# A change to a kernel

A Trainium2 kernel in Tile. Each change is traced through the code before it is run; then its result is given, and at the end why.

## The inputs

From the reference program:

~~~python
D_MODEL = 1024
BATCH = 1
SEQ = 256
DEPTH = 1
MEM_LEN = 256
DA_HEADS = 8
DA_DK = D_MODEL // (2 * DA_HEADS)
DA_DV = 2 * DA_DK
Q_BLOCK = 128
RET_HEADS = 4
RET_DV = D_MODEL // RET_HEADS
RET_DK = RET_DV // 2
RET_CHUNK = 128
MEM_HEADS = 4
MEM_DH = D_MODEL // MEM_HEADS
N_BRANCH = 3
BRANCH_W = D_MODEL
N_GROUPS = 4
EXPERTS_PER_GROUP = 4
N_EXPERTS = N_GROUPS * EXPERTS_PER_GROUP
EXPERT_TOPK = 2
D_FF_EXPERT = D_MODEL // 2
DEEPNORM_ALPHA = (2.0 * DEPTH) ** 0.25
DEEPNORM_BETA = (8.0 * DEPTH) ** -0.25
EPS = 1e-5
SPLIT_SIZES = (DA_HEADS * 2 * DA_DK, DA_HEADS * 2 * DA_DK, DA_HEADS * DA_DV,
               RET_HEADS * RET_DK, RET_HEADS * RET_DK, RET_HEADS * RET_DV, RET_HEADS * RET_DV,
               MEM_HEADS * MEM_DH, N_BRANCH * D_MODEL)
SPLIT_POINTS = tuple(int(v) for v in np.cumsum(SPLIT_SIZES)[:-1])
IN_WIDTH = int(sum(SPLIT_SIZES))
VALUE_SLOTS = (2, 5)
_first_inputs = first_inputs
_narrow_inputs = first_inputs
DEPTH_2 = 2
BLOCK = 128
def setup_inputs(seed=0):
    out = dict(first_inputs(seed))
    for name, value in second_inputs(seed + 1).items():
        if name != "x":
            out[name + "_2"] = value
    return out
def setup_inputs(seed=0):
    import zlib
    import numpy as np
    out = dict(_drawn_inputs(seed))
    spreads = {}
    factors = {}
    for name, (base, spread) in spreads.items():
        noise = np.random.default_rng([zlib.crc32(name.encode()), seed]).standard_normal(out[name].shape)
        drawn = base * np.exp(spread * noise) if base else spread * noise
        out[name] = __import__('jax').numpy.asarray(drawn.astype(out[name].dtype))
    for name, factor in factors.items():
        out[name] = (out[name] * factor).astype(out[name].dtype)
    return out
~~~

## The kernel

This version passes the check below. Parts that the changes do not touch are left out, as marked.

~~~python
import math
import numpy as np
import concourse.bass as bass
from concourse import mybir
F32 = mybir.dt.float32
F32R = mybir.dt.float32r
I32 = mybir.dt.int32
ALU = mybir.AluOpType
AF = mybir.ActivationFunctionType
AX = mybir.AxisListType.X
D = 1024
T = 256
KT = 8
# ... lines 14 to 16 left out
LAM_INIT = 0.8 - 0.6 * math.exp(-0.3 * 0)
BIG = 1e30
CAP = 128
N_RING = 8
N_HL = 4
N_B = 10
N_S = 9
COLS = {}
# ... lines 25 to 31 stand in the diff
ROWS = {n: i for i, n in enumerate(("ln1", "ln2", "n00", "n01", "n10", "n11", "sg"))}
SROW = {"b_r": (0, 20), "sink": (20, 28), "lam": (28, 284)}
def shape_tables():
    i = np.arange(128)
    ident = np.eye(128, dtype=np.float32)
    triu = (i[:, None] < i[None, :]).astype(np.float32)
    ones = np.ones((128, 128), np.float32)
    iota = np.broadcast_to(i[None, :], (128, 128)).astype(np.float32)
    dec = np.broadcast_to(8.0 - np.arange(8)[None, :], (128, 8)).astype(np.float32)
    basic = np.concatenate([ident, triu, ones, iota, dec], 1)
# ... lines 42 to 47 left out
    lg = np.log(1.0 - 2.0 ** (-5.0 - np.arange(4)))
# ... lines 49 to 52 left out
    for tt in range(2):
# ... lines 54 to 56 left out
    band = np.zeros((2, 128, 4, 256), np.float64)
# ... lines 58 to 63 left out
    band = band.transpose(1, 0, 2, 3).reshape(128, 2048).astype(np.float32)
    return {"t_basic": basic, "t_da": da, "t_ret": ret, "t_gqa": gqa, "t_band": band}
def layout(v):
    def feat(a, n):
        return np.asarray(a).reshape(n, 128).T
# ... lines 69 to 72 left out
    o["memT"] = xt(v["mem"])
    o["x"] = np.asarray(v["x"]).reshape(256, 1024)
    lg, lb = np.asarray(v["ln_g_2"]), np.asarray(v["ln_b_2"])
# ... lines 76 to 82 stand in the diff
    o["srow"] = np.concatenate([np.asarray(a).reshape(1, -1) for a in (
        v["b_rg"], v["b_re"], v["ev_sink_2"], v["da_lambda"])], 1)
    o["w_r1"] = np.concatenate([np.asarray(v["w_rg"])[0], np.asarray(v["w_re"])[0]], 1)
# ... lines 86 to 88 left out
    for n, name, shape in (
            ("w_in", "w_in", (1024, 10240)), ("w_mem_kv", "w_mem_kv", (1024, 2048)),
            ("w_branch", "w_branch", (3, 1024, 1024)), ("w_o", "w_o", (1024, 1024)),
            ("w1", "w1", (16, 1024, 512)), ("w3", "w3", (16, 1024, 512)), ("w2", "w2", (16, 512, 1024)),
            ("ada_w", "ada_w_2", (2, 1024, 6144)), ("ada_b", "ada_b_2", (2, 6144)),
            ("ev_w_in", "ev_w_in_2", (1024, 1280)), ("ev_pool_w", "ev_pool_w_2", (4, 128, 128)),
# ... lines 95 to 101 left out
def body(tc, I, out, stop=None):
    nc = tc.nc
    V, A, P, G = nc.vector, nc.scalar, nc.tensor, nc.gpsimd
    PS = bass.MemoryType.PSUM
    ring = tc.tile_pool(name="ring", bufs=N_RING)
    hlp = tc.tile_pool(name="hl", bufs=N_HL)
    con = tc.tile_pool(name="con", bufs=1)
    bp = tc.tile_pool(name="big", bufs=N_B)
    sp = tc.tile_pool(name="small", bufs=N_S)
    tp = tc.tile_pool(name="tiny", bufs=2)
    pp = tc.tile_pool(name="psum", bufs=2, space=PS)
    import contextlib
    with contextlib.ExitStack() as st:
        ring, hlp, con, bp, sp, tp, pp = [st.enter_context(p) for p in (ring, hlp, con, bp, sp, tp, pp)]
        def big(shape, dt=F32, name="b"):
            return bp.tile([128] + shape, dt, name=name, tag="B")
        def sm(shape, dt=F32, name="s"):
            return sp.tile([128] + shape, dt, name=name, tag="S")
        def tiny(shape, name, dt=F32, bufs=2):
            return tp.tile([128] + shape, dt, name=name, tag=name, bufs=bufs)
        def ps(shape, tag, dt=F32, parts=128):
            return pp.tile([parts] + shape, dt, name="ps_" + tag, tag=tag, bufs={"acc": 4, "y": 2, "m": 2}[tag])
# ... lines 124 to 127 left out
        def split(src, shape):
            h = hlp.tile([128] + shape, F32R, name="h", tag="h")
            l = hlp.tile([128] + shape, F32R, name="l", tag="l")
            A.copy(h, src)
            V.tensor_tensor(l, src, h.bitcast(F32), op=ALU.subtract)
            return h, l
        def mm3(o, ah, al, bh, bl, first, last):
            P.matmul(o, ah, bh, start=first, stop=False)
            P.matmul(o, ah, bl, start=False, stop=False)
            P.matmul(o, al, bh, start=False, stop=last)
        def dense_f_pair(raw, xh, xl, view=None):
            o = ps([2, 256], "acc")
# ... lines 140 to 152 left out
        def w_cols(w, c0, n=256):
            return w[:, c0:c0 + n].rearrange("(k p) n -> p k n", p=128)
        def dense_f(w, c0, n, xh, xl, evac):
# ... lines 156 to 194 stand in the diff
                b = ps([4, 128], "m")
                for j in range(4):
# ... lines 197 to 226 stand in the diff
        w_in = I["w_in"]
        def keep_f(dst, half=False):
            def ev(i, o):
                if i % 2:
                    A.copy(dst[:, 2 * i:2 * i + 2], o)
                else:
                    V.tensor_copy(dst[:, 2 * i:2 * i + 2], o)
            return ev
        def keep_t(dst):
            def ev(c, tt, o):
                if tt:
                    A.copy(dst[:, tt, c * 512:(c + 1) * 512], o)
                else:
                    V.tensor_copy(dst[:, tt, c * 512:(c + 1) * 512], o)
            return ev
        mk = big([8, 256], name="mk")
# ... lines 243 to 255 stand in the diff
        lp = con.tile([128, 2, 64], F32, name="lp")
        V.tensor_tensor(lp, lv[:, :, 0], lv[:, :, 1], op=ALU.mult)
        ls = con.tile([128, 2], F32, name="ls")
        V.tensor_reduce(ls, lp, op=ALU.add, axis=AX)
# ... lines 260 to 266 left out
        V.tensor_scalar(cth, cth, 0.5, 0.5, op0=ALU.mult, op1=ALU.add)
# ... lines 268 to 270 left out
        yh, yl = big([8, 256], F32R, "yh"), big([8, 256], F32R, "yl")
        sc = 256 ** -0.5
# ... lines 273 to 308 left out
        def gate_branch(n, yh, yl, first):
            for i in range(4):
                th = sm([2, 256], name="th")
                raw = ld(w_cols(w_in, 7168 + n * 1024 + i * 256), [8, 256])
                o = dense_f_pair(raw, xh, xl)
                for j in range(2):
                    f = n * 8 + 2 * i + j
                    A.activation(th[:, j], o[:, j], AF.Tanh, bias=hbg[:, f:f + 1], scale=0.5)
                raw = ld(w_cols(I["w_branch"][n], i * 256), [8, 256])
                o = dense_f_pair(raw, yh, yl)
                m = merged[:, 2 * i:2 * i + 2]
                if first:
                    V.scalar_tensor_tensor(m, th, 1.0, o, op0=ALU.add, op1=ALU.mult)
                else:
                    V.scalar_tensor_tensor(th, th, 1.0, o, op0=ALU.add, op1=ALU.mult)
                    V.tensor_tensor(m, m, th, op=ALU.add)
        gate_branch(2, yh, yl, True)
# ... lines 326 to 360 stand in the diff
            vh = slice(h * 128, (h + 1) * 128)
            P.matmul(o[:, 0], aT[:, 256:384], dv_[:, 0, vh], start=True, stop=True)
# ... lines 363 to 387 left out
        yh, yl = big([8, 256], F32R, "yh"), big([8, 256], F32R, "yl")
        for h in range(4):
# ... lines 390 to 414 left out
            for j in range(2):
                f = 2 * h + j
                A.activation(y[:, j], zt[:, j], AF.Identity, bias=col("gn_b")[:, f:f + 1], scale=col("gn_g")[:, f:f + 1])
            fs = slice(2 * h, 2 * h + 2)
            V.scalar_tensor_tensor(y, y, 0.5, rg[:, fs], op0=ALU.mult, op1=ALU.mult)
# ... lines 420 to 429 stand in the diff
                for kk in range(2):
                    raw = ld(I["ada_w"][l, kk * 512:(kk + 1) * 512, c0:c0 + 512]
                             .rearrange("(k p) n -> p k n", p=128), [4, 512])
                    for j in range(4):
# ... lines 434 to 452 stand in the diff
            A.activation(gh[:, fs], merged[:, fs], AF.Copy, scale=0.5)
            V.scalar_tensor_tensor(gl[:, fs], merged[:, fs], 0.5, gh[:, fs].bitcast(F32), op0=ALU.mult, op1=ALU.subtract)
# ... lines 455 to 469 stand in the diff
            mx = tiny([2], name + "m")
            V.tensor_reduce(mx, vals, op=ALU.max, axis=AX)
# ... lines 472 to 532 left out
        def route_top2(tT, wr):
            o = logits(tT, wr, 8)
            lg = tiny([2, 8], "lg2", bufs=1)
            V.tensor_copy(lg, o)
            o1, v1 = first_max(lg, 8, "t1")
            V.scalar_tensor_tensor(lg, o1, -BIG, lg, op0=ALU.mult, op1=ALU.add)
            o2, v2 = first_max(lg, 8, "t2")
            V.tensor_tensor(v2, v2, v1, op=ALU.subtract)
            e2 = tiny([2], "e2", bufs=1)
            A.activation(e2, v2, AF.Exp)
            den = tiny([2], "den", bufs=1)
            V.tensor_scalar(den, e2, 1.0, None, op0=ALU.add)
            V.reciprocal(den, den)
            V.tensor_tensor(e2, e2, den, op=ALU.mult)
            comb, mask = tiny([2, 8], "comb", bufs=1), tiny([2, 8], "mask", bufs=1)
            V.tensor_tensor(mask, o1, o2, op=ALU.add)
            V.tensor_tensor(o1, o1, bc(den, 8), op=ALU.mult)
# ... lines 550 to 556 stand in the diff
            P.matmul(rk[:, 1], ones, mask[:, 0], start=True, stop=False)
            P.matmul(rk[:, 1], triu, mask[:, 1], start=False, stop=True)
            P.matmul(rk[:, 2], ones, mask[:, 0], start=True, stop=False)
# ... lines 560 to 562 left out
            cnti = tiny([1], "cnti", I32, bufs=1)
            V.tensor_copy(cnti, cnt)
            pos = tiny([2, E], "pos", bufs=1)
# ... lines 566 to 573 stand in the diff
                    for w in (wg, wu):
                        for kk in range(2):
                            seq.append((w[e, kk * 512:(kk + 1) * 512, cs].rearrange("(k p) n -> p k n", p=128), [4, 512]))
                if i > 0:
                    e, c = units[i - 1]
                    for kk in range(2):
                        r0 = c * 512 + kk * 256
                        seq.append((wd[e, r0:r0 + 256, :].rearrange("(k p) n -> p k n", p=128), [2, 1024]))
            loaded = []
            def need(i):
# ... lines 584 to 627 stand in the diff
                for tt in range(2):
                    for j in range(2):
                        V.tensor_scalar(S[:, tt, j], iota, pos[:, tt, 2 * q + j:2 * q + j + 1], None, op0=ALU.is_equal)
# ... lines 631 to 656 left out
            def in_half(e, widx):
                o = ps([512], "acc")
                xg = pair[e]["xg"]
                for kk in range(2):
                    raw = need(widx + kk)
                    for g in range(2):
                        h, l = split(raw[:, 2 * g:2 * g + 2], [2, 512])
                        for j in range(2):
                            k = kk * 4 + g * 2 + j
                            mm3(o, xg[:, 0, k], xg[:, 1, k], h[:, j], l[:, j], k == 0, k == KT - 1)
                return o
            def down(i, hh, widx):
# ... lines 669 to 702 left out
                if e % 2:
                    for tt in range(2):
                        for hf in range(2):
                            hs = slice(hf * 512, (hf + 1) * 512)
                            b = ps([512], "m")
                            for n, (ee, i_) in enumerate(((e - 1, 0), (e - 1, 1), (e, 0), (e, 1))):
# ... lines 709 to 752 stand in the diff
            V.tensor_tensor(b1, col(bname), scm, op=ALU.mult)
# ... lines 754 to 792 stand in the diff
            raw = ring.tile([128, 8, 256], F32, name="w", tag="w")
            for b in range(2):
# ... lines 795 to 797 left out
        raw = ld(w_cols(ew, 1024), [8, 256])
        h, l = split(raw[:, :, 0:128], [8, 128])
        o = ps([256], "acc")
# ... lines 801 to 804 left out
        o = ps([2, 128], "acc")
        for tt in range(2):
            ts = slice(tt * 128, (tt + 1) * 128)
# ... lines 808 to 826 stand in the diff
                pr = slice(kv * 64, kv * 64 + 64)
                s = ps([2, 256], "y")
# ... lines 829 to 832 left out
                mx = tiny([2], "mx")
# ... lines 834 to 851 left out
                A.copy(pT, b)
                for n in range(2):
# ... lines 854 to 860 stand in the diff
                P.matmul(b, pt_[:, n, g * 128:(g + 1) * 128], band[:, n, g], start=n == 0, stop=n == 1)
            pl = sm([256], name="pl")
# ... lines 863 to 865 left out
            psc = col("pool_scale")[:, g:g + 1]
            A.activation(mixh[:, g], b, AF.Copy, scale=psc)
# ... lines 868 to 878 stand in the diff
            raw = ld(I["f_down"][i * 256:(i + 1) * 256, :].rearrange("(k p) n -> p k n", p=128), [2, 1024])
            for j in range(2):
                h, l = split(raw[:, j], [1024])
                for tt in range(2):
                    ts = slice(tt * 128, (tt + 1) * 128)
                    for hf in range(2):
                        hs = slice(hf * 512, (hf + 1) * 512)
                        mm3(yb[tt][hf], fh[:, j, ts], fl[:, j, ts], h[:, hs], l[:, hs],
                            i == 0 and j == 0, i == NP - 1 and j == 1)
        prev = None
        for i in range(NP):
# ... lines 890 to 893 left out
            raw = ld(w_cols(I["f_up"], i * 256), [8, 256])
# ... lines 895 to 897 left out
            A.copy(fh, sg)
            V.tensor_tensor(fl, sg, fh.bitcast(F32), op=ALU.subtract)
# ... lines 900 to 929 stand in the diff
            for tt in range(2):
                P.matmul(b[:, tt], vv[:, tt, g * 128:(g + 1) * 128], wsT[:, g], start=True, stop=True)
            s = sm([2, 128], name="sv")
            V.tensor_tensor(s, b, bsr[:, g, None, :].to_broadcast([128, 2, 128]), op=ALU.add)
            sf = s.rearrange("p a n -> p (a n)")
# ... lines 935 to 967 stand in the diff
    I = {n: nc.dram_tensor("in_%s_dram" % n, a.shape, mybir.dt.from_np(a.dtype), kind="ExternalInput").ap()
         for n, a in arrays.items()}
# ... lines 970 to 980 left out
~~~

## The check

Each version is built for the chip and then run in the instruction-level simulator with its race detector on. The run must end, and the outputs must be finite and agree with the reference within bounds. A version can fail by a data race, a semaphore race, a deadlock, NaN or inf, wrong values, a read of memory that it has not written, or a refusal by the build. The simulator fills memory that was never written with NaN and refuses most reads of bytes that still belong to an earlier tile. Tile gives a tile its slot at its first write; tiles of one tag take their slots in the order in which the code first writes them, while other ready work may be reordered; a deadlock over slots is found when the kernel is built. The race detector takes semaphore waits and drains, with what follows from them, as order. Queue order serves between TensorE's matmuls and transposes, except in the row-tile case below; on another engine it does not order a compute instruction's write after an earlier compute instruction's read, whatever the distance. It also counts as data races, when nothing orders them, two engines on one PSUM bank and 32-partition quadrant, reads included; two matmuls from different row tiles of one tiling mode into one bank and quadrant; and two Pool instructions in which different Q7 cores both read or both write the same 16 partitions, the cores being counted from each operand's start partition. A wait on an engine's compute instruction covers its earlier compute instructions. Most reads of SBUF or PSUM bytes last written under another tensor's name are refused, padding included.

## Change 1, to the kernel above

~~~diff
--- before.py
+++ after.py
@@ -25,7 +25,7 @@
 _n = 0
 for _name, _w in (("b_gate", 24), ("norm_g", 1), ("gn_g", 8), ("gn_b", 8), ("pool_scale", 4),
                   ("ln2_g", 8), ("ln2_b", 8), ("g00", 8), ("b00", 8), ("g01", 8), ("b01", 8),
-                  ("c", 8)):
+                  ("c", 8), ("ada_b", 96), ("ln1_g", 8), ("ln1_b", 8), ("g10", 8), ("b10", 8)):
     COLS[_name] = (_n, _n + _w)
     _n += _w
 N_COLS = _n
@@ -76,7 +76,8 @@
     o["cols"] = np.concatenate([
         feat(v["b_gate"], 24), feat(v["da_norm_g"], 1), feat(v["ret_gn_g"], 8), feat(v["ret_gn_b"], 8),
         feat(v["ev_pool_scale_2"], 4), feat(v["ln2_g"], 8), feat(v["ln2_b"], 8),
-        feat(lg[0, 0], 8), feat(lb[0, 0], 8), feat(lg[0, 1], 8), feat(lb[0, 1], 8), feat(v["c_2"], 8)], 1)
+        feat(lg[0, 0], 8), feat(lb[0, 0], 8), feat(lg[0, 1], 8), feat(lb[0, 1], 8), feat(v["c_2"], 8), feat(v["ada_b_2"], 96),
+        feat(v["ln1_g"], 8), feat(v["ln1_b"], 8), feat(lg[1, 0], 8), feat(lb[1, 0], 8)], 1)
     o["rows"] = np.concatenate([np.asarray(a).reshape(1, 1024) for a in (
         v["ln1_g"], v["ln1_b"], v["ln2_g"], v["ln2_b"], lg[0, 0], lb[0, 0], lg[0, 1], lb[0, 1],
         lg[1, 0], lb[1, 0], lg[1, 1], lb[1, 1], v["od_sg_ln_g_2"], v["od_sg_ln_b_2"])], 0).reshape(7, 2048)
@@ -156,39 +157,61 @@
             for i in range(n // 256):
                 raw = ld(w_cols(w, c0 + i * 256), [8, 256])
                 evac(i, dense_f_pair(raw, xh, xl))
-        def dense_t(w, c0, n, xh, xl, evac):
+        def dense_t(w, c0, n, xh, xl, evac, apart=()):
             for c in range(n // 512):
                 o = [ps([512], "acc"), ps([512], "acc")]
+                gr = []
+                def prod(tt, g):
+                    h, l = gr[g]
+                    ts = slice(tt * 128, (tt + 1) * 128)
+                    for j in range(2):
+                        k = g * 2 + j
+                        mm3(o[tt], xh[:, k, ts], xl[:, k, ts], h[:, j], l[:, j], k == 0, k == KT - 1)
                 for kk in range(2):
                     raw = ld(w[kk * 512:(kk + 1) * 512, c0 + c * 512:c0 + (c + 1) * 512]
                              .rearrange("(k p) n -> p k n", p=128), [4, 512])
                     for g in range(2):
-                        h, l = split(raw[:, 2 * g:2 * g + 2], [2, 512])
-                        for tt in range(2):
-                            for j in range(2):
-                                k = kk * 4 + g * 2 + j
-                                ts = slice(tt * 128, (tt + 1) * 128)
-                                mm3(o[tt], xh[:, k, ts], xl[:, k, ts], h[:, j], l[:, j], k == 0, k == KT - 1)
+                        gr.append(split(raw[:, 2 * g:2 * g + 2], [2, 512]))
+                        if c not in apart:
+                            prod(0, 2 * kk + g)
+                            prod(1, 2 * kk + g)
                 for tt in range(2):
+                    if c in apart:
+                        for g in range(4):
+                            prod(tt, g)
                     evac(c, tt, o[tt])
         def rsqrt(dst, src, shape):
             v = tiny(shape, "rs%d" % int(np.prod(shape)))
             V.tensor_scalar(v, src, EPS, None, op0=ALU.add)
             G.tensor_tensor(dst, v, mhalf[:, 0:1].to_broadcast([128] + shape) if len(shape) == 1
                             else mhalf[:, 0:1, None].to_broadcast([128] + shape), op=ALU.pow)
-        def ln_stats(t, tt):
-            s6 = tiny([2, 6], "ln6")
-            for i in range(2):
-                V.bn_stats(s6[:, i], t[:, tt, i * 512:(i + 1) * 512])
+        def ln_new():
+            return [tiny([2, 6], "ln6", bufs=4) for _ in range(2)]
+        def ln_part(s6, t, tt, hf):
+            V.bn_stats(s6[tt][:, hf], t[:, tt, hf * 512:(hf + 1) * 512])
+        def ln_norm(s6, t, tt):
             mv = tiny([2], "lnmv")
-            V.bn_aggr(mv, s6)
+            V.bn_aggr(mv, s6[tt])
             r = tiny([1], "lnr")
             rsqrt(r, mv[:, 1:2], [1])
-            return mv, r
+            nm = tiny([1], "lnm")
+            V.scalar_tensor_tensor(nm, mv[:, 0:1], -1.0, r, op0=ALU.mult, op1=ALU.mult)
+            V.tensor_scalar(t[:, tt, 0:512], t[:, tt, 0:512], mv[:, 0:1], r[:, 0:1], op0=ALU.subtract, op1=ALU.mult)
+            A.activation(t[:, tt, 512:1024], t[:, tt, 512:1024], AF.Identity, bias=nm, scale=r)
+        def ln_affine(t, tt, rows):
+            V.tensor_tensor(t[:, tt], t[:, tt], rows[:, 0], op=ALU.mult)
+            V.tensor_tensor(t[:, tt], t[:, tt], rows[:, 1], op=ALU.add)
+        def affine_feat(dst, b, s1, b1, k0):
+            for j in range(4):
+                k = k0 + j
+                if j % 2:
+                    A.activation(dst[:, j], b[:, j], AF.Identity, bias=b1[:, k:k + 1], scale=s1[:, k:k + 1])
+                else:
+                    V.tensor_scalar(dst[:, j], b[:, j], s1[:, k:k + 1], b1[:, k:k + 1], op0=ALU.mult, op1=ALU.add)
         def row_pair(name):
             t = big([2, 1024], name="rows")
             i = ROWS[name]
-            G.dma_start(t, I["rows"][i:i + 1].rearrange("o (a n) -> o a n", a=2).to_broadcast([128, 2, 1024]))
+            nc.sync.dma_start(t, I["rows"][i:i + 1].rearrange("o (a n) -> o a n", a=2).to_broadcast([128, 2, 1024]))
             return t
         def to_feat(src, tt, emit):
             for q in range(2):
@@ -197,30 +220,11 @@
                     k = q * 4 + j
                     P.transpose(b[:, j], src[:, tt, k * 128:(k + 1) * 128], ident)
                 emit(q * 4, b)
-        basic = con.tile([128, 520], F32, name="basic")
-        nc.sync.dma_start(basic, I["t_basic"])
-        ident, triu, ones = basic[:, 0:128], basic[:, 128:256], basic[:, 256:384]
-        iota, dec = basic[:, 384:512], basic[:, 512:520]
-        identr = con.tile([128, 128], F32R, name="identr")
-        V.tensor_copy(identr, ident)
-        cols = con.tile([128, N_COLS], F32, name="cols")
-        G.dma_start(cols, I["cols"])
-        srow = con.tile([128, 284], F32, name="srow")
-        G.dma_start(srow, I["srow"].to_broadcast([128, 284]))
-        mhalf = con.tile([128, 1], F32, name="mhalf")
-        V.memset(mhalf, -0.5)
-        def col(name):
-            a, b = COLS[name]
-            return cols[:, a:b]
-        hbg = con.tile([128, 24], F32, name="hbg")
-        V.tensor_scalar(hbg, col("b_gate"), 0.5, None, op0=ALU.mult)
-        ng = con.tile([128, 1], F32, name="ng")
-        V.tensor_scalar(ng, col("norm_g"), 1.0 - LAM_INIT, None, op0=ALU.mult)
-        def hl_of(src, sh=None, sl=None, shape=(8, 256)):
-            h = big(list(shape), F32R, "ah") if sh is None else sh
-            l = big(list(shape), F32R, "al") if sl is None else sl
-            A.copy(h, src)
-            V.tensor_tensor(l, src, h.bitcast(F32), op=ALU.subtract)
+        def hl_of(src):
+            h, l = big([8, 256], F32R, "ah"), big([8, 256], F32R, "al")
+            for k in range(0, 8, 2):
+                A.copy(h[:, k:k + 2], src[:, k:k + 2])
+                V.tensor_tensor(l[:, k:k + 2], src[:, k:k + 2], h[:, k:k + 2].bitcast(F32), op=ALU.subtract)
             return h, l
         mT = ld(I["memT"].rearrange("p (k t) -> p k t", k=8), [8, 256])
         mh, ml = hl_of(mT)
@@ -243,13 +247,36 @@
         dense_f(I["w_mem_kv"], 0, 1024, mh, ml, keep_f(mk))
         xT = ld(I["xT"].rearrange("p (k t) -> p k t", k=8), [8, 256])
         xh, xl = hl_of(xT)
+        basic = con.tile([128, 520], F32, name="basic")
+        nc.sync.dma_start(basic, I["t_basic"])
+        ident, triu, ones = basic[:, 0:128], basic[:, 128:256], basic[:, 256:384]
+        iota, dec = basic[:, 384:512], basic[:, 512:520]
+        identr = con.tile([128, 128], F32R, name="identr")
+        V.tensor_copy(identr, ident)
+        cols = con.tile([128, N_COLS], F32, name="cols")
+        nc.sync.dma_start(cols, I["cols"])
+        srow = con.tile([128, 284], F32, name="srow")
+        nc.sync.dma_start(srow, I["srow"].to_broadcast([128, 284]))
+        wr1 = con.tile([128, 8, 20], F32, name="wr1")
+        nc.sync.dma_start(wr1, I["w_r1"].rearrange("(k p) n -> p k n", p=128))
+        wr2 = con.tile([128, 8, 8], F32, name="wr2")
+        nc.sync.dma_start(wr2, I["w_r2"].rearrange("(k p) n -> p k n", p=128))
+        mhalf = con.tile([128, 1], F32, name="mhalf")
+        V.memset(mhalf, -0.5)
+        def col(name):
+            a, b = COLS[name]
+            return cols[:, a:b]
+        hbg = con.tile([128, 24], F32, name="hbg")
+        V.tensor_scalar(hbg, col("b_gate"), 0.5, None, op0=ALU.mult)
+        ng = con.tile([128, 1], F32, name="ng")
+        V.tensor_scalar(ng, col("norm_g"), 1.0 - LAM_INIT, None, op0=ALU.mult)
         mv = big([2, 1024], name="mv")
         dense_t(I["w_mem_kv"], 1024, 1024, mh, ml, keep_t(mv))
         mq = big([8, 256], name="mq")
         dense_f(w_in, 6144, 1024, xh, xl, keep_f(mq))
         tab = big([1920], name="tab")
-        G.dma_start(tab[:, 0:384], I["t_da"])
-        G.dma_start(tab[:, 384:1920], I["t_ret"])
+        nc.sync.dma_start(tab[:, 0:384], I["t_da"])
+        nc.sync.dma_start(tab[:, 384:1920], I["t_ret"])
         t_da = tab[:, 0:384]
         t_ret = tab[:, 384:1920].rearrange("p (h n) -> p h n", h=4)
         lv = srow[:, SROW["lam"][0]:SROW["lam"][1]].rearrange("p (a b n) -> p a b n", a=2, b=2)
@@ -326,35 +353,36 @@
         yh, yl = big([8, 256], F32R, "yh"), big([8, 256], F32R, "yl")
         sc = 64 ** -0.5
         for h in range(8):
-            s = sp.tile([128, 2, 384], F32, name="dS", tag="dS", bufs=1)
+            s = [sm([384], name="dS") for _ in range(2)]
             sl_ = -(2.0 ** (-(h + 1.0))) / sc
             for c in range(2):
                 pr = slice(c * 64, (c + 1) * 64)
                 sp_ = ps([384], "y")
                 P.matmul(sp_[:, 0:256], dq[pr, h, 128:256], dk[pr, h, :], start=True, stop=True)
                 P.matmul(sp_[:, 256:384], dq[pr, h, 0:128], dk[pr, h, 0:128], start=True, stop=True)
-                V.scalar_tensor_tensor(s[:, c], t_da, sl_, sp_, op0=ALU.mult, op1=ALU.add)
+                V.scalar_tensor_tensor(s[c], t_da, sl_, sp_, op0=ALU.mult, op1=ALU.add)
             mx = tiny([2, 2], "mx4")
-            V.tensor_reduce(mx[:, 0], s[:, :, 256:384], op=ALU.max, axis=AX)
-            V.tensor_reduce(mx[:, 1], s[:, :, 0:256], op=ALU.max, axis=AX)
+            for c in range(2):
+                V.tensor_reduce(mx[:, 0, c:c + 1], s[c][:, 256:384], op=ALU.max, axis=AX)
+                V.tensor_reduce(mx[:, 1, c:c + 1], s[c][:, 0:256], op=ALU.max, axis=AX)
             nb = tiny([2, 2], "nb4")
             V.tensor_scalar(nb, mx, -sc, None, op0=ALU.mult)
             su = tiny([2, 2], "su4")
             rng = (slice(256, 384), slice(0, 256))
             for tt in range(2):
                 for c in range(2):
-                    A.activation(s[:, c, rng[tt]], s[:, c, rng[tt]], AF.Exp, bias=nb[:, tt, c:c + 1], scale=sc,
+                    A.activation(s[c][:, rng[tt]], s[c][:, rng[tt]], AF.Exp, bias=nb[:, tt, c:c + 1], scale=sc,
                                  accum_out=su[:, tt, c:c + 1])
             r = tiny([2, 2], "r4")
             V.reciprocal(r, su)
             V.tensor_scalar(r[:, :, 1], r[:, :, 1], nlam[:, 0:1], None, op0=ALU.mult)
             for tt in range(2):
-                V.tensor_scalar(s[:, 1, rng[tt]], s[:, 1, rng[tt]], r[:, tt, 1:2], None, op0=ALU.mult)
-                V.scalar_tensor_tensor(s[:, 0, rng[tt]], s[:, 0, rng[tt]], r[:, tt, 0:1], s[:, 1, rng[tt]],
+                V.tensor_scalar(s[1][:, rng[tt]], s[1][:, rng[tt]], r[:, tt, 1:2], None, op0=ALU.mult)
+                V.scalar_tensor_tensor(s[0][:, rng[tt]], s[0][:, rng[tt]], r[:, tt, 0:1], s[1][:, rng[tt]],
                                        op0=ALU.mult, op1=ALU.add)
             at = ps([384], "m")
             for j in range(3):
-                P.transpose(at[:, j * 128:(j + 1) * 128], s[:, 0, j * 128:(j + 1) * 128], ident)
+                P.transpose(at[:, j * 128:(j + 1) * 128], s[0][:, j * 128:(j + 1) * 128], ident)
             aT = sm([384], name="aT")
             A.copy(aT, at)
             o = ps([2, 128], "m")
@@ -420,10 +448,12 @@
             A.copy(yh[:, fs], y)
             V.tensor_tensor(yl[:, fs], y, yh[:, fs].bitcast(F32), op=ALU.subtract)
         def ada(l, q, want):
+            one = 1.0 if q in (1, 2, 4, 5) else 0.0
             if want == "col":
                 dst = con.tile([128, 8], F32, name="ac%d%d" % (l, q))
             else:
                 dst = bp.tile([128, 1024], F32, name="ar%d%d" % (l, q), tag="B")
+                nc.sync.dma_start(dst, I["ada_b"][l:l + 1, q * 1024:(q + 1) * 1024].to_broadcast([128, 1024]))
             for c in range(2):
                 c0 = q * 1024 + c * 512
                 a = ps([512], "acc")
@@ -434,19 +464,28 @@
                         P.matmul(a[32 * j:32 * j + 32], cz[:, kk * 4 + j], raw[:, j], start=kk == 0, stop=kk == 1)
                 sb = sm([512], name="ada")
                 A.copy(sb, a)
-                G.dma_start(sb[1:2, :], I["ada_b"][l:l + 1, c0:c0 + 512])
                 b = ps([512], "acc")
                 if want == "col":
                     for j in range(4):
                         P.matmul(b[:, j:j + 1], sb[:, j * 128:(j + 1) * 128], ones[:, 0:1], start=True, stop=True)
-                    V.tensor_scalar(dst[:, c * 4:c * 4 + 4], b[:, 0:4], 1.0 if q in (1, 4) else 0.0, None, op0=ALU.add)
+                    k0 = (l * 6 + q) * 8 + c * 4
+                    V.scalar_tensor_tensor(dst[:, c * 4:c * 4 + 4], b[:, 0:4], one, col("ada_b")[:, k0:k0 + 4],
+                                           op0=ALU.add, op1=ALU.add)
                 else:
+                    cs = slice(c * 512, (c + 1) * 512)
                     P.matmul(b, ones, sb, start=True, stop=True)
-                    V.tensor_scalar(dst[:, c * 512:(c + 1) * 512], b, 0.0 if q in (0, 3) else 1.0, None, op0=ALU.add)
+                    V.scalar_tensor_tensor(dst[:, cs], b, one, dst[:, cs], op0=ALU.add, op1=ALU.add)
             return dst
-        gate_branch(1, yh, yl, False)
+        def ada_col(l, q, row):
+            b = ps([8], "acc")
+            for k in range(8):
+                P.matmul(b[:, k:k + 1], row[0:1, k * 128:(k + 1) * 128], ones[0:1, 0:1], start=True, stop=True)
+            dst = con.tile([128, 8], F32, name="acc%d%d" % (l, q))
+            V.tensor_copy(dst, b)
+            return dst
         sh_m0 = ada(0, 0, "col")
         sc_m0 = ada(0, 1, "col")
+        gate_branch(1, yh, yl, False)
         gh, gl = big([8, 256], F32R, "gh"), big([8, 256], F32R, "gl")
         for i in range(4):
             fs = slice(2 * i, 2 * i + 2)
@@ -455,15 +494,12 @@
         xr = big([2, 1024], name="xr")
         nc.sync.dma_start(xr, I["x"].rearrange("(a p) n -> p a n", p=128))
         rows = row_pair("ln1")
+        s6 = ln_new()
         def ev_o(c, tt, o):
             x_ = xr[:, tt, c * 512:(c + 1) * 512]
             V.scalar_tensor_tensor(x_, x_, ALPHA1, o, op0=ALU.mult, op1=ALU.add)
-        dense_t(I["w_o"], 0, 1024, gh, gl, ev_o)
-        def ln_full(t, tt, rows):
-            mv, r = ln_stats(t, tt)
-            V.tensor_scalar(t[:, tt], t[:, tt], mv[:, 0:1], r[:, 0:1], op0=ALU.subtract, op1=ALU.mult)
-            V.tensor_tensor(t[:, tt], t[:, tt], rows[:, 0], op=ALU.mult)
-            V.tensor_tensor(t[:, tt], t[:, tt], rows[:, 1], op=ALU.add)
+            ln_part(s6, xr, tt, c)
+        dense_t(I["w_o"], 0, 1024, gh, gl, ev_o, apart=(1,))
         def done(t):
             nc.sync.dma_start(out.rearrange("o (a p) n -> p (o a) n", p=128), t)
         def first_max(vals, n, name):
@@ -550,7 +586,7 @@
             V.tensor_tensor(o2, o2, bc(e2, 8), op=ALU.mult)
             V.tensor_tensor(comb, o1, o2, op=ALU.add)
             return comb, mask
-        def moe(name, th_, tl_, tT, comb, mask, acc, E, F, wg, wu, wd, out_row):
+        def moe(th_, tl_, tT, comb, mask, acc, E, F, wg, wu, wd, out_row, s6):
             NCH = F // 512
             rk = ps([3, E], "y")
             P.matmul(rk[:, 0], triu, mask[:, 0], start=True, stop=True)
@@ -566,8 +602,9 @@
             V.scalar_tensor_tensor(pos, rk[:, 0:2], 1.0, mask, op0=ALU.add, op1=ALU.mult)
             V.tensor_scalar(pos, pos, -1.0, None, op0=ALU.add)
             units = [(e, c) for e in range(E) for c in range(NCH)]
-            seq = []
+            seq, first = [], []
             for i in range(len(units) + 1):
+                first.append(len(seq))
                 if i < len(units):
                     e, c = units[i]
                     cs = slice(c * 512, (c + 1) * 512)
@@ -584,44 +621,6 @@
                 while len(loaded) <= i:
                     loaded.append(ld(*seq[len(loaded)]))
                 return loaded[i]
-            need(N_RING - 1)
-            n_max = nc.values_load(cnti[0:1, 0:1], min_val=0, max_val=T)
-            with tc.If(n_max > CAP):
-                cov = tiny([2, E], "cov", bufs=1)
-                V.scalar_tensor_tensor(cov, pos, CAP - 0.5, comb, op0=ALU.is_gt, op1=ALU.mult)
-                with tc.For_i(0, E, 1) as e:
-                    for f in range(F // 128):
-                        fs = slice(f * 128, (f + 1) * 128)
-                        w1 = hlp.tile([128, 8, 128], F32, name="fw1", tag="h")
-                        nc.sync.dma_start(w1, wg[bass.ds(e, 1), :, fs].rearrange("o (k p) n -> p (o k) n", p=128))
-                        w3 = hlp.tile([128, 8, 128], F32, name="fw3", tag="l")
-                        nc.sync.dma_start(w3, wu[bass.ds(e, 1), :, fs].rearrange("o (k p) n -> p (o k) n", p=128))
-                        w2 = hlp.tile([128, 1024], F32, name="fw2", tag="h")
-                        nc.sync.dma_start(w2, wd[bass.ds(e, 1), fs, :].rearrange("o p n -> p (o n)"))
-                        g, u = ps([256], "acc"), ps([256], "acc")
-                        for k in range(KT):
-                            P.matmul(g, w1[:, k], tT[:, k], start=k == 0, stop=k == KT - 1)
-                        for k in range(KT):
-                            P.matmul(u, w3[:, k], tT[:, k], start=k == 0, stop=k == KT - 1)
-                        hT = sm([256], name="fhT")
-                        A.activation(hT, g, AF.Silu)
-                        V.tensor_tensor(hT, hT, u, op=ALU.mult)
-                        for tt in range(2):
-                            for hf in range(2):
-                                y = ps([512], "y")
-                                hs = slice(hf * 512, (hf + 1) * 512)
-                                P.matmul(y, hT[:, tt * 128:(tt + 1) * 128], w2[:, hs], start=True, stop=True)
-                                if out_row is None:
-                                    V.scalar_tensor_tensor(acc[:, tt, hs], y, cov[:, tt, 0:1], acc[:, tt, hs],
-                                                           op0=ALU.mult, op1=ALU.add)
-                                else:
-                                    yy = sm([512], name="fyy")
-                                    V.scalar_tensor_tensor(yy, y, cov[:, tt, 0:1], out_row[:, hs],
-                                                           op0=ALU.mult, op1=ALU.mult)
-                                    V.tensor_tensor(acc[:, tt, hs], acc[:, tt, hs], yy, op=ALU.add)
-                    nxt = tiny([2, E], "nxt", bufs=1)
-                    V.tensor_copy(nxt[:, :, 0:E - 1], cov[:, :, 1:E])
-                    V.tensor_copy(cov[:, :, 0:E - 1], nxt[:, :, 0:E - 1])
             pair = {}
             def gather(q):
                 S = sm([2, 2, 128], F32R, "S")
@@ -709,44 +708,86 @@
                                 P.matmul(b, pair[ee]["ST"][:, tt * 128:(tt + 1) * 128], pair[ee]["ys"][:, i_, hs],
                                          start=n == 0, stop=n == 3)
                             V.tensor_tensor(acc[:, tt, hs], acc[:, tt, hs], b, op=ALU.add)
-            gather(0)
-            prev = None
-            w = 0
-            for i, (e, c) in enumerate(units):
+                            if e == E - 1:
+                                ln_part(s6, acc, tt, hf)
+            def halves(i):
+                e, w = units[i][0], first[i]
                 g = in_half(e, w)
-                w += 2
                 sg = sm([512], name="sg")
                 A.activation(sg, g, AF.Silu)
-                u = in_half(e, w)
-                w += 2
+                u = in_half(e, w + 2)
                 hh = sm([512], name="hh")
                 V.tensor_tensor(hh, sg, u, op=ALU.mult)
-                if prev is not None:
-                    down(i - 1, prev, w)
-                    w += 2
+                return hh
+            gather(0)
+            need(3)
+            prev = halves(0)
+            need(3 + N_RING)
+            fw, fs2 = big([2, 8, 128], name="fw"), big([2048], name="fs2")
+            w1, w3, w2, hT = fw[:, 0], fw[:, 1], fs2[:, 0:1024], fs2[:, 1024:1280]
+            g, u, yf = ps([256], "acc"), ps([256], "acc"), [ps([512], "y") for _ in range(2)]
+            n_max = nc.values_load(cnti[0:1, 0:1], min_val=0, max_val=T)
+            with tc.If(n_max > CAP):
+                cov = tiny([2, E], "cov", bufs=1)
+                V.scalar_tensor_tensor(cov, pos, CAP - 0.5, comb, op0=ALU.is_gt, op1=ALU.mult)
+                with tc.For_i(0, E, 1) as e:
+                    for f in range(F // 128):
+                        fs = slice(f * 128, (f + 1) * 128)
+                        nc.sync.dma_start(w1, wg[bass.ds(e, 1), :, fs].rearrange("o (k p) n -> p (o k) n", p=128))
+                        nc.sync.dma_start(w3, wu[bass.ds(e, 1), :, fs].rearrange("o (k p) n -> p (o k) n", p=128))
+                        nc.sync.dma_start(w2, wd[bass.ds(e, 1), fs, :].rearrange("o p n -> p (o n)"))
+                        for k in range(KT):
+                            P.matmul(g, w1[:, k], tT[:, k], start=k == 0, stop=k == KT - 1)
+                        for k in range(KT):
+                            P.matmul(u, w3[:, k], tT[:, k], start=k == 0, stop=k == KT - 1)
+                        A.activation(hT, g, AF.Silu)
+                        V.tensor_tensor(hT, hT, u, op=ALU.mult)
+                        for tt in range(2):
+                            for hf in range(2):
+                                y = yf[hf]
+                                hs = slice(hf * 512, (hf + 1) * 512)
+                                P.matmul(y, hT[:, tt * 128:(tt + 1) * 128], w2[:, hs], start=True, stop=True)
+                                if out_row is None:
+                                    V.scalar_tensor_tensor(acc[:, tt, hs], y, cov[:, tt, 0:1], acc[:, tt, hs],
+                                                           op0=ALU.mult, op1=ALU.add)
+                                else:
+                                    yy = fs2[:, 1536:2048]
+                                    V.scalar_tensor_tensor(yy, y, cov[:, tt, 0:1], out_row[:, hs],
+                                                           op0=ALU.mult, op1=ALU.mult)
+                                    V.tensor_tensor(acc[:, tt, hs], acc[:, tt, hs], yy, op=ALU.add)
+                    nxt = tiny([2, E], "nxt", bufs=1)
+                    V.tensor_copy(nxt[:, :, 0:E - 1], cov[:, :, 1:E])
+                    V.tensor_copy(cov[:, :, 0:E - 1], nxt[:, :, 0:E - 1])
+            if NCH == 1:
+                gather(1)
+            for i in range(1, len(units)):
+                e, c = units[i]
+                hh = halves(i)
+                down(i - 1, prev, first[i] + 4)
                 if c == NCH - 1 and e % 2 == 0 and e + 2 < E:
                     gather(e // 2 + 1)
                 prev = hh
-            down(len(units) - 1, prev, w)
+            down(len(units) - 1, prev, first[len(units)])
         x1T = big([8, 256], name="x1T")
         x1h, x1l = big([2, 1024], F32R, "x1h"), big([2, 1024], F32R, "x1l")
-        wr1 = con.tile([128, 8, 20], F32, name="wr1")
-        G.dma_start(wr1, I["w_r1"].rearrange("(k p) n -> p k n", p=128))
         for tt in range(2):
-            ln_full(xr, tt, rows)
+            ln_norm(s6, xr, tt)
             def ev(k0, b, tt=tt):
-                A.copy(x1T[:, k0:k0 + 4, tt * 128:(tt + 1) * 128], b)
+                affine_feat(x1T[:, k0:k0 + 4, tt * 128:(tt + 1) * 128], b, col("ln1_g"), col("ln1_b"), k0)
             to_feat(xr, tt, ev)
+        comb, mask = route_hier(x1T, wr1)
+        for tt in range(2):
+            ln_affine(xr, tt, rows)
             A.copy(x1h[:, tt], xr[:, tt])
             V.tensor_tensor(x1l[:, tt], xr[:, tt], x1h[:, tt].bitcast(F32), op=ALU.subtract)
             A.activation(xr[:, tt], xr[:, tt], AF.Copy, scale=ALPHA1)
         if stop == "x1":
             return done(xr)
-        comb, mask = route_hier(x1T, wr1)
-        moe("e1", x1h, x1l, x1T, comb, mask, xr, 16, 512, I["w1"], I["w3"], I["w2"], None)
+        s6 = ln_new()
+        moe(x1h, x1l, x1T, comb, mask, xr, 16, 512, I["w1"], I["w3"], I["w2"], None, s6)
         if stop == "m1":
             return done(xr)
-        def norm_mod(t, rname, sname, bname, scm, shm):
+        def norm_mod(s6, t, rname, sname, bname, scm, shm):
             rows = row_pair(rname)
             s1, b1 = tiny([8], "s1"), tiny([8], "b1")
             V.tensor_tensor(s1, col(sname), scm, op=ALU.mult)
@@ -754,39 +795,36 @@
             V.tensor_tensor(b1, b1, shm, op=ALU.add)
             hh, hl = big([8, 256], F32R, "hh"), big([8, 256], F32R, "hl")
             for tt in range(2):
-                mv, r = ln_stats(t, tt)
-                V.tensor_scalar(t[:, tt], t[:, tt], mv[:, 0:1], r[:, 0:1], op0=ALU.subtract, op1=ALU.mult)
+                ln_norm(s6, t, tt)
                 def ev(k0, b, tt=tt):
                     v = sm([4, 128], name="hv")
                     ts = slice(tt * 128, (tt + 1) * 128)
-                    for j in range(4):
-                        k = k0 + j
-                        if j % 2:
-                            A.activation(v[:, j], b[:, j], AF.Identity, bias=b1[:, k:k + 1], scale=s1[:, k:k + 1])
-                        else:
-                            V.tensor_scalar(v[:, j], b[:, j], s1[:, k:k + 1], b1[:, k:k + 1], op0=ALU.mult, op1=ALU.add)
+                    affine_feat(v, b, s1, b1, k0)
                     A.copy(hh[:, k0:k0 + 4, ts], v)
                     V.tensor_tensor(hl[:, k0:k0 + 4, ts], v, hh[:, k0:k0 + 4, ts].bitcast(F32), op=ALU.subtract)
                 to_feat(t, tt, ev)
-            for tt in range(2):
-                V.tensor_tensor(t[:, tt], t[:, tt], rows[:, 0], op=ALU.mult)
-                V.tensor_tensor(t[:, tt], t[:, tt], rows[:, 1], op=ALU.add)
-            return hh, hl
-        def residual(t, row):
+            def finish():
+                for tt in range(2):
+                    ln_affine(t, tt, rows)
+            return hh, hl, finish
+        def residual(t, row, s6):
             def ev(c, tt, o):
                 cs = slice(c * 512, (c + 1) * 512)
                 y = sm([512], name="rr")
                 V.tensor_tensor(y, o, row[:, cs], op=ALU.mult)
                 V.scalar_tensor_tensor(t[:, tt, cs], t[:, tt, cs], ALPHA2, y, op0=ALU.mult, op1=ALU.add)
+                ln_part(s6, t, tt, c)
             return ev
         xx = xr
-        hh, hl = norm_mod(xx, "ln2", "ln2_g", "ln2_b", sc_m0, sh_m0)
+        hh, hl, fin = norm_mod(s6, xx, "ln2", "ln2_g", "ln2_b", sc_m0, sh_m0)
         if stop == "x2":
+            fin()
             return done(xx)
         ew = I["ev_w_in"]
         pq = big([2048], name="pq")
         pt_ = pq[:, 0:1024].rearrange("p (a n) -> p a n", a=2)
         qT = pq[:, 1024:2048].rearrange("p (a n) -> p a n", a=4)
+        dense_t(ew, 0, 512, hh, hl, keep_t(pt_), apart=(0,))
         kT = sm([256], name="kT")
         vt = sm([2, 128], name="vt")
         for i in range(2):
@@ -808,19 +846,20 @@
             for k in range(KT):
                 mm3(o[:, tt], hh[:, k, ts], hl[:, k, ts], h[:, k], l[:, k], k == 0, k == KT - 1)
         V.tensor_copy(vt, o)
+        fin()
         t_gqa = sm([2, 256], name="gqa")
-        G.dma_start(t_gqa, I["t_gqa"].rearrange("p (a n) -> p a n", a=2))
+        nc.sync.dma_start(t_gqa, I["t_gqa"].rearrange("p (a n) -> p a n", a=2))
         band = big([2, 4, 256], name="band")
-        G.dma_start(band, I["t_band"].rearrange("p (a g n) -> p a g n", a=2, g=4))
+        nc.sync.dma_start(band, I["t_band"].rearrange("p (a g n) -> p a g n", a=2, g=4))
         wpool = sm([4, 128], name="wpool")
-        G.dma_start(wpool, I["ev_pool_w"].rearrange("g c d -> c g d"))
+        nc.sync.dma_start(wpool, I["ev_pool_w"].rearrange("g c d -> c g d"))
         mixh, mixl = big([8, 256], F32R, "mixh"), big([8, 256], F32R, "mixl")
         sc = 64 ** -0.5
         sink = srow[:, SROW["sink"][0]:SROW["sink"][1]]
         sinks = con.tile([128, 8], F32, name="sinks")
         V.tensor_scalar(sinks, sink, 1.0 / sc, None, op0=ALU.mult)
         for h2 in range(4):
-            ob = ps([256], "y")
+            ob = ps([256], "m")
             for hb in range(2):
                 h = 2 * h2 + hb
                 kv, j = h // 4, h % 4
@@ -854,7 +893,6 @@
                     P.matmul(ob[hb * 64:hb * 64 + 64], vt[:, n, kv * 64:kv * 64 + 64], pT[:, n], start=n == 0, stop=n == 1)
             A.copy(mixh[:, 4 + h2], ob)
             V.tensor_tensor(mixl[:, 4 + h2], ob, mixh[:, 4 + h2].bitcast(F32), op=ALU.subtract)
-        dense_t(ew, 0, 512, hh, hl, keep_t(pt_))
         for g in range(4):
             b = ps([256], "m")
             for n in range(2):
@@ -868,11 +906,14 @@
             V.scalar_tensor_tensor(mixl[:, g], b, psc, mixh[:, g].bitcast(F32), op0=ALU.mult, op1=ALU.subtract)
         gm0 = ada(0, 2, "row")
         sh_f0, sc_f0 = ada(0, 3, "col"), ada(0, 4, "col")
-        dense_t(I["ev_w_out"], 0, 1024, mixh, mixl, residual(xx, gm0))
-        hh, hl = norm_mod(xx, "n00", "g00", "b00", sc_f0, sh_f0)
+        gf0 = ada(0, 5, "row")
+        s6 = ln_new()
+        dense_t(I["ev_w_out"], 0, 1024, mixh, mixl, residual(xx, gm0, s6), apart=(1,))
+        hh, hl, fin = norm_mod(s6, xx, "n00", "g00", "b00", sc_f0, sh_f0)
         if stop == "x3":
+            fin()
             return done(xx)
-        gf0 = ada(0, 5, "row")
+        sh_m1, sc_m1 = ada(1, 0, "col"), ada(1, 1, "col")
         NP = 11
         yb = [[ps([512], "y"), ps([512], "y")], [ps([512], "m"), ps([512], "m")]]
         def ffn_down(i, fh, fl):
@@ -900,30 +941,38 @@
             if prev is not None:
                 ffn_down(i - 1, *prev)
             prev = (fh, fl)
-        sh_m1, sc_m1 = ada(1, 0, "col"), ada(1, 1, "col")
+            if i == 0:
+                fin()
         ffn_down(NP - 1, *prev)
-        ev = residual(xx, gf0)
+        s6 = ln_new()
+        ev = residual(xx, gf0, s6)
         for tt in range(2):
             for hf in range(2):
                 ev(hf, tt, yb[tt][hf])
-        hh, hl = norm_mod(xx, "n01", "g01", "b01", sc_m1, sh_m1)
+        hh, hl, fin = norm_mod(s6, xx, "n01", "g01", "b01", sc_m1, sh_m1)
         if stop == "x4":
+            fin()
             return done(xx)
+        gm1 = ada(1, 2, "row")
         uT, vv = big([8, 256], name="uT"), big([2, 1024], name="vv")
+        s6 = ln_new()
         def ev_v(c, tt, o):
             A.activation(vv[:, tt, c * 512:(c + 1) * 512], o, AF.Gelu_apprx_tanh)
+            ln_part(s6, vv, tt, c)
         def ev_u(i, o):
             A.activation(uT[:, 2 * i:2 * i + 2], o, AF.Gelu_apprx_tanh)
-        dense_t(I["od_w_in"], 1024, 1024, hh, hl, ev_v)
+        dense_t(I["od_w_in"], 1024, 1024, hh, hl, ev_v, apart=(0,))
         rows = row_pair("sg")
         for tt in range(2):
-            ln_full(vv, tt, rows)
-        dense_f(I["od_w_in"], 0, 1024, hh, hl, ev_u)
+            ln_norm(s6, vv, tt)
+            ln_affine(vv, tt, rows)
         wsb = big([2048], name="wsb")
         wsT = wsb[:, 0:1024].rearrange("p (g n) -> p g n", g=8)
         bsr = wsb[:, 1024:2048].rearrange("p (g n) -> p g n", g=8)
-        G.dma_start(wsb[:, 0:1024], I["w_sT"])
-        G.dma_start(wsb[:, 1024:2048], I["b_s"].to_broadcast([128, 1024]))
+        nc.sync.dma_start(wsb[:, 0:1024], I["w_sT"])
+        nc.sync.dma_start(wsb[:, 1024:2048], I["b_s"].to_broadcast([128, 1024]))
+        dense_f(I["od_w_in"], 0, 1024, hh, hl, ev_u)
+        fin()
         uh, ul = big([8, 256], F32R, "uh"), big([8, 256], F32R, "ul")
         for g in range(8):
             b = ps([2, 128], "m")
@@ -935,33 +984,40 @@
             V.tensor_tensor(sf, sf, uT[:, g], op=ALU.mult)
             A.copy(uh[:, g], sf)
             V.tensor_tensor(ul[:, g], sf, uh[:, g].bitcast(F32), op=ALU.subtract)
-        gm1 = ada(1, 2, "row")
         shr, scr = ada(1, 3, "row"), ada(1, 4, "row")
-        dense_t(I["od_w_out"], 0, 1024, uh, ul, residual(xx, gm1))
+        shc, scc = ada_col(1, 3, shr), ada_col(1, 4, scr)
+        s6 = ln_new()
+        dense_t(I["od_w_out"], 0, 1024, uh, ul, residual(xx, gm1, s6), apart=(1,))
         gf1 = ada(1, 5, "row")
         rows = row_pair("n10")
         hT = big([8, 256], name="hT")
         ht = big([2, 1024], name="ht")
         th_, tl_ = big([2, 1024], F32R, "th"), big([2, 1024], F32R, "tl")
-        wr2 = con.tile([128, 8, 8], F32, name="wr2")
-        G.dma_start(wr2, I["w_r2"].rearrange("(k p) n -> p k n", p=128))
+        s1, b1 = tiny([8], "s1"), tiny([8], "b1")
+        V.tensor_tensor(s1, col("g10"), scc, op=ALU.mult)
+        V.tensor_tensor(b1, col("b10"), scc, op=ALU.mult)
+        V.tensor_tensor(b1, b1, shc, op=ALU.add)
         for tt in range(2):
-            ln_full(xx, tt, rows)
+            ln_norm(s6, xx, tt)
+            def ev(k0, b, tt=tt):
+                affine_feat(hT[:, k0:k0 + 4, tt * 128:(tt + 1) * 128], b, s1, b1, k0)
+            to_feat(xx, tt, ev)
+        comb, mask = route_top2(hT, wr2)
+        for tt in range(2):
+            ln_affine(xx, tt, rows)
             V.tensor_tensor(ht[:, tt], xx[:, tt], scr, op=ALU.mult)
             V.tensor_tensor(ht[:, tt], ht[:, tt], shr, op=ALU.add)
-            def ev(k0, b, tt=tt):
-                A.copy(hT[:, k0:k0 + 4, tt * 128:(tt + 1) * 128], b)
-            to_feat(ht, tt, ev)
             A.copy(th_[:, tt], ht[:, tt])
             V.tensor_tensor(tl_[:, tt], ht[:, tt], th_[:, tt].bitcast(F32), op=ALU.subtract)
             A.activation(xx[:, tt], xx[:, tt], AF.Copy, scale=ALPHA2)
         if stop == "x5":
             return done(xx)
-        comb, mask = route_top2(hT, wr2)
-        moe("e2", th_, tl_, hT, comb, mask, xx, 8, 3584, I["m_gate"], I["m_up"], I["m_down"], gf1)
+        s6 = ln_new()
+        moe(th_, tl_, hT, comb, mask, xx, 8, 3584, I["m_gate"], I["m_up"], I["m_down"], gf1, s6)
         rows = row_pair("n11")
         for tt in range(2):
-            ln_full(xx, tt, rows)
+            ln_norm(s6, xx, tt)
+            ln_affine(xx, tt, rows)
             nc.sync.dma_start(out[0, tt * 128:(tt + 1) * 128, :], xx[:, tt])
 def build(nc, arrays, stop=None):
     import concourse.tile as tile
~~~

### Trace

1. Hunks in order.
- `COLS`/`layout`: columns `ada_b` (96), `ln1_g`, `ln1_b`, `g10`, `b10` added.
- `dense_t`: `apart` holds four `split` pairs (tags h, l, 4 slots each) before the products.
- `ln_new`/`ln_part`/`ln_norm`/`ln_affine`/`affine_feat`: tag ln6 gets 4 slots, new tag lnm; `row_pair` moves to the sync queue.
- Constants move below `xh`; `hl_of` works in four pieces; table DMAs move to sync.
- Attention: `s` becomes two tiles of tag S; tag dS goes.
- `ada`: bias added after the matmul; new `ada_col`.
- `moe`: the `If` follows `halves(0)`; `fw`, `fs2` (tag B), `g`, `u` (acc), `yf` (y) are made outside it; extra `gather(1)`.
- Router inputs `x1T`, `hT` come from `affine_feat`; `norm_mod` returns `finish`.
- The pooling `dense_t` moves up; `ob` goes from tag y to tag m.
- `ada` calls move; `wsb` and `fin()` move in the gating block.

2. Do the columns line up? The names in `COLS` and the arrays in `layout` are appended in the same order. `feat(ada_b_2, 96)` puts l·6144 + q·1024 + k·128 in column l·48 + q·8 + k, which equals `k0 = (l * 6 + q) * 8 + c * 4` plus j. The constant `one` covers q = 1, 4 (col) and q = 1, 2, 4, 5 (row) as the two old expressions did for the calls made. The removed DMA overwrote `sb[1:2]`; that row now comes from `A.copy(sb, a)`, and its content depends on `cz`, whose lines are left out.

3. Does `apart` overrun h and l? Four splits take 4 h and 4 l slots, with `N_HL = 4`. Earlier pairs are read by earlier work only, so they free. `prod(tt, g)` runs g = 0..3, k = 0..7, `first` at k = 0 and `last` at k = 7, each `o[tt]` in its own bank. Exactly four fit.

4. Are moved constants written before use? Before `basic`, only `hl_of`, `dense_f` and `keep_f` run; none of their printed lines names `ident`, `cols` or `mhalf`.

5. Statistics. `ev_o`, `residual`, `ev_v` and the last scatter (`e == E - 1`, odd for E = 16 and 8) each write `s6[tt][:, hf]` for both halves before `V.bn_aggr(mv, s6[tt])`. At most two pairs overlap, 4 slots. `bias=nm, scale=r` gives x·r − mean·r, the same value as the VectorE half.

6. Is `affine_feat` legal on PSUM? It alternates ScalarE and VectorE on one bank `b`. The Trainium skill (PSUM — Partial Sum Buffer) counts two engines reading one bank and quadrant as a collision; Tile serializes same-bank pairs of engines within a tensor, and these are one tensor. For `hT`: s1 = g10·scc, b1 = b10·scc + shc reproduces (norm·g + b)·scr + shr. `ada_col` writes eight columns with K = 1 matmuls from partition 0, one row tile, all columns read after.

7. `moe` weight indices. Unit 0 owns 0..3, `first[1] = 4`; trip 1 of the list has 4..7 in for unit 1 and 8, 9 down for unit 0, so `first[i] + 4` is right; the tail `first[len(units)]` holds two down loads. `need(11)` loads 4..11, eight ring slots, after 0..3 are consumed in `halves(0)`. None waits on the `If`.

8. The extra `gather(1)`. With NCH = 1 the old i = 0 trip (c = 0, e = 0) called it; the loop now starts at 1, so the call replaces it. With NCH = 7 the trip i = 6 still calls it. At i = 2, `halves(2)` finds `pair[2]`.

9. Slots at the `If`. PSUM: `rk` (y) is last read for `pos` and the count; the `halves(0)` accumulators are freed by `sg`, `hh`. So 2 acc and 2 y are free. Tag B for the first `moe`: `xr`, `x1T`, `x1h`, `x1l`, `fw`, `fs2`. For the second: `xx`, `gf1`, `hT`, `th_`, `tl_`, `fw`, `fs2` = 7 of 10, `shr`, `scr`, `ht`, `rows` having been read before. What `gather(0)` holds is left out. Inside, every read of `w1`, `w3`, `w2`, `hT`, `yy` follows a write in the same trip.

10. Does `ob` in tag m block? m has 2 slots. `ob` is first written at `P.matmul(ob[hb * 64:...` after hb = 0's transpose tile `b`, which `A.copy(pT, b)` frees. At hb = 1, `b` takes the other slot. The line that creates `b` is left out; one `b` per head fits.

11. Tag B after the FFN. `xx`, `hh`, `hl`, `rows` (n01, held to `fin()`), `gm1`, `uT`, `vv`, `rows` (sg), `wsb` = 9. `dense_f` and `fin()` free four. Then `uh`, `ul`, `shr`, `scr` with `xx`, `gm1`, `uT`, `vv`, `wsb` = 9. After the g loop three go; `gf1`, `rows`, `hT`, `ht`, `th_`, `tl_` join `xx`, `shr`, `scr` = 9. In the FFN: `xx`, `hh`, `hl`, `rows`, `gf0`. Attention: `xx`, `pq`, `band`, `mixh`, `mixl` = 5, `hh`, `hl` and `rows` having been read before. The peak of 9 stays under 10.

12. The moved pooling call. `pt_ = pq[:, 0:1024].rearrange("p (a n) -> p a n", a=2)` is [2, 512]; `keep_t` writes both tt with c = 0, before the band matmuls read it. `hh` and `hl` are complete by then.

13. `fin()` placement. Between `norm_mod` and `fin()`, nothing printed reads `xx`; each `fin()` precedes the next `residual`. In the FFN it runs at i = 0, VectorE only, needing no PSUM slot.

14. `ada(1, 0/1)` before the FFN uses acc and S only; `yb` takes y and m at first write, after `to_feat`. Here ring tiles are written in code order and each is consumed by work that precedes later loads.

15. Tag S in attention: two [384] tiles and `aT` per head, 1.5 KiB each, below the [512] tiles. `s[0]` and `s[1]` both start at partition 0. Removing dS frees 3 KiB; the additions are under 1 KiB. The DMAs moved to sync are F32 to F32 with no cast.

16. Weighing. No printed line gives a certain fault. The riskiest new accesses are the SBUF and PSUM tiles made outside the `If` and first written inside its loop, where a slot shortage would be a build deadlock; the counts of step 9 close it as far as printed, with `ob` in m second, closed by `A.copy(pT, b)`. The forecast is a pass, with deadlock the next most likely.

Verdict before the run: it passes the check (chance of passing: 62 in 100).

### Result

The version passed the check.

## Why change 1 passed

A near version deadlocked:

~~~text
DeadlockException: Deadlock detected!
Tile fhT_12268 (needed by I-12229, BassTileConditionalBlock from kernel.py::727) is waiting for a slot of tag 'S' of pool 'small' (bufs=9); only 1 of that tag's slots is held (by ST_12038), but this control-flow block can't start until as many are free as its body uses.
Tile w_13744 (needed by I-13745, InstDMACopy from kernel.py::127) is waiting for a slot of tag 'w' (without tag= or offset=, a tile's tag is its name) of pool 'ring' (bufs=8); all of that tag's slots are held by w_12199, w_12201, w_12203, w_12205, w_12207, w_12209, w_12211, w_12213.
[cut]
~~~

From that version to this one (the hunks that bear on the fault; one other is left out):

~~~diff
--- before.py
+++ after.py
@@ -724,4 +724,7 @@
             prev = halves(0)
             need(3 + N_RING)
+            fw, fs2 = big([2, 8, 128], name="fw"), big([2048], name="fs2")
+            w1, w3, w2, hT = fw[:, 0], fw[:, 1], fs2[:, 0:1024], fs2[:, 1024:1280]
+            g, u, yf = ps([256], "acc"), ps([256], "acc"), [ps([512], "y") for _ in range(2)]
             n_max = nc.values_load(cnti[0:1, 0:1], min_val=0, max_val=T)
             with tc.If(n_max > CAP):
@@ -731,21 +734,16 @@
                     for f in range(F // 128):
                         fs = slice(f * 128, (f + 1) * 128)
-                        w1 = hlp.tile([128, 8, 128], F32, name="fw1", tag="h")
                         nc.sync.dma_start(w1, wg[bass.ds(e, 1), :, fs].rearrange("o (k p) n -> p (o k) n", p=128))
-                        w3 = hlp.tile([128, 8, 128], F32, name="fw3", tag="l")
                         nc.sync.dma_start(w3, wu[bass.ds(e, 1), :, fs].rearrange("o (k p) n -> p (o k) n", p=128))
-                        w2 = hlp.tile([128, 1024], F32, name="fw2", tag="h")
                         nc.sync.dma_start(w2, wd[bass.ds(e, 1), fs, :].rearrange("o p n -> p (o n)"))
-                        g, u = ps([256], "acc"), ps([256], "acc")
                         for k in range(KT):
                             P.matmul(g, w1[:, k], tT[:, k], start=k == 0, stop=k == KT - 1)
                         for k in range(KT):
                             P.matmul(u, w3[:, k], tT[:, k], start=k == 0, stop=k == KT - 1)
-                        hT = sm([256], name="fhT")
                         A.activation(hT, g, AF.Silu)
                         V.tensor_tensor(hT, hT, u, op=ALU.mult)
                         for tt in range(2):
                             for hf in range(2):
-                                y = ps([512], "y")
+                                y = yf[hf]
                                 hs = slice(hf * 512, (hf + 1) * 512)
                                 P.matmul(y, hT[:, tt * 128:(tt + 1) * 128], w2[:, hs], start=True, stop=True)
@@ -754,5 +752,5 @@
                                                            op0=ALU.mult, op1=ALU.add)
                                 else:
-                                    yy = sm([512], name="fyy")
+                                    yy = fs2[:, 1536:2048]
                                     V.scalar_tensor_tensor(yy, y, cov[:, tt, 0:1], out_row[:, hs],
                                                            op0=ALU.mult, op1=ALU.mult)
~~~

The riskiest place is the `tc.If(n_max > CAP)` block, which this change moves behind `gather(0)` and `halves(0)`. The deciding rule comes from the message: a control-flow block "can't start until as many are free as its body uses".

In the near version the body still made `hT = sm([256], name="fhT")`, and `fyy` when `out_row` is set, inside `for f in range(F // 128)`. That is 4 tiles of tag S at F = 512 and 28 + 112 = 140 at F = 3584. The message shows the block waiting on tag S with one of 9 slots held by ST_12038. In the printed lines `ST` is read only by the scatter matmuls after the block, whose inputs come through `split` tiles of tags h and l first written after the block's own tiles of those tags, so that slot cannot free while the block waits; the second `moe` is likely the one meant. The wait of w_13744 follows: the 8 ring slots likely hold the loads of `need(3 + N_RING)`, consumed after the block.

Before the change the block stood ahead of `gather(0)`, so no `ST` existed yet. The passing version makes `fw, fs2` (tag B) and `g, u, yf` once, before the `If`, with `hT` at `fs2[:, 1024:1280]` and `yy = fs2[:, 1536:2048]`. The body then asks for no S slot. The pass is a simulator result; a chip run is not run.

The trace in hindsight. Step 9 decided it: it counted acc, y and B slots for the tiles made before the `If` (7 of 10 in B for the second `moe`). It did not state the block rule and left out what `gather(0)` holds, which is where the near version stuck.

Step 11 is false in "`dense_f` and `fin()` free four": they free three, `hh`, `hl` and the n01 `rows`. The fourth, the sg `rows`, is last read by `ln_affine(vv, tt, rows)` ahead of them, so the counts of 9 stand. Two uses of "only" are too narrow, without effect on the verdict: in step 4 `ld` runs before `basic` as well, and in step 14 `ada` in "col" form also takes a `con` tile and ring loads.

Steps 2 (`cz`), 4, 9 (`gather`) and 10 (the creation of `b`) rested on left-out lines. The pass settles these doubts for the simulator, along with the `ob` move to tag m.

To carry over. When a `tc.If` block moves later in the code, count per tag the tiles its unrolled body uses, up to the tag's `bufs`, and set them against the slots held by other tiles written before the block and still read after it.
